# A change to a kernel

A Trainium2 kernel in Tile. Each change is traced through the code before it is run; then its result is given, and at the end why.

## The inputs

From the reference program:

~~~python
D_MODEL = 1024
BATCH = 1
SEQ = 1024
DEPTH = 1
DEC_BATCH = 8
DEC_SEQ = 4
PAST_LEN = 8192
PAGE_SIZE = 128
A_WIDTH = D_MODEL // 2
A_GROUPS = 4
A_GROUP_DIM = A_WIDTH // A_GROUPS
CHUNK = 128
B_HEADS = 8
HEAD_DIM = 64
B_WIDTH = B_HEADS * HEAD_DIM
KV_HEADS = 2
GQA = B_HEADS // KV_HEADS
BLOCK = 64
N_SELECT = 16
WINDOW = 512
CMP_HIDDEN = HEAD_DIM
N_KV_SLOTS = 6
N_PAGED_SLOTS = 4
QBLOCK = 128
D_FF = ((8 * D_MODEL // 3) + 127) // 128 * 128
CONV_W = 3
EPS = 1e-6
NEG = -1e30
FORCE_SCORE = 1e4
PAD_POS = -(2 ** 30)
KV_COLS = N_KV_SLOTS * KV_HEADS * HEAD_DIM
IN_COLS = 2 * A_WIDTH + B_WIDTH + KV_COLS + 3 * B_HEADS + 2 * D_MODEL
SPLIT_IDX = (2 * A_WIDTH, 2 * A_WIDTH + B_WIDTH, 2 * A_WIDTH + B_WIDTH + KV_COLS,
             2 * A_WIDTH + B_WIDTH + KV_COLS + 3 * B_HEADS)
kernel_name = "hybrid_gmlp_nsa_convffn_adaln_step"
~~~

The reference program's inputs, by name, type and shape:

~~~text
x_prompt: float32 [1, 1024, 1024]
x_sample: float32 [8, 4, 1024]
cache_kv: float32 [1, 640, 128, 4, 2, 64]
state_kv_win: float32 [1, 8, 512, 2, 2, 64]
state_ffn_conv: float32 [1, 8, 2, 5632]
page_table: int32 [8, 64]
c_prompt: float32 [1, 1024]
c_sample: float32 [8, 1024]
w_ada: float32 [1, 1024, 6144]
b_ada: float32 [1, 6144]
g_norm1: float32 [1, 1024]
w_in: float32 [1, 1024, 4376]
ln_v_g: float32 [1, 512]
ln_v_b: float32 [1, 512]
w_spatial: float32 [1, 4, 128, 128]
b_spatial: float32 [1, 4, 128]
cmp_pe: float32 [1, 2, 64, 64]
cmp_w1: float32 [1, 2, 64, 64, 64]
cmp_b1: float32 [1, 2, 64]
cmp_w2: float32 [1, 2, 64, 64]
cmp_b2: float32 [1, 2, 64]
w_branch_a: float32 [1, 512, 1024]
w_branch_b: float32 [1, 512, 1024]
w_out: float32 [1, 1024, 1024]
g_norm2: float32 [1, 1024]
w_up: float32 [1, 1024, 5632]
w_conv: float32 [1, 3, 5632]
b_conv: float32 [1, 5632]
w_down: float32 [1, 2816, 1024]
g_final: float32 [1024]
~~~

## The kernel

This version passes the check below. Parts that the changes do not touch are left out, as marked.

~~~python
# ... lines 1 to 4 stand in the diff
F32 = mybir.dt.float32
F32R = mybir.dt.float32r
BF = mybir.dt.bfloat16
I32 = mybir.dt.int32
AF = mybir.ActivationFunctionType
OP = mybir.AluOpType
AX = mybir.AxisListType
PSUM = bass.MemoryType.PSUM
R = 1056
NP = 1024
CH = ((0, 384), (384, 768), (768, 1056))
HR, HB = 528, 264
EPS = 1e-6
NEG = -1e30
AHEAD = 2
# ... lines 20 to 35 left out
            kw["bufs"] = bufs
        return self.pool.tile(shape, dt, **kw)
    def release(self):
        self.pool.release()
# ... lines 40 to 47 stand in the diff
    dram = TP(tc.alloc_tile_pool(name="dram", bufs=1, space=bass.MemoryType.DRAM))
    psum = TP(tc.alloc_tile_pool(name="psum", bufs=1, space=PSUM))
    def pA():
        return psum([128, 512], F32, "A", 3)
    def pT():
        return psum([128, 512], F32, "T", 2)
    def pO():
        return psum([128, 512], F32, "O", 1)
    def pU():
        return psum([128, 512], F32, "U", 2)
    C = new_pool("consts")
    C2 = new_pool("consts2", "right")
    S = new_pool("slots")
    NS = 24
    def slot(dt=F32):
        return S([128, R], dt, "S", NS)
    ident = C([128, 128])
    pool.memset(ident, 1.0)
    pool.affine_select(out=ident, in_=ident, pattern=[[-1, 128]], compare_op=OP.is_equal,
                       fill=0.0, base=0, channel_multiplier=1)
    identb = C2([128, 128], BF)
    dve.tensor_copy(identb, ident)
    ones = C([128, 1])
    pool.memset(ones, 1.0)
    maskb = C2([128, 256], BF)
# ... lines 73 to 77 left out
    rep = C2([128, 128])
# ... lines 79 to 82 left out
    cg4 = C2([128, 4])
# ... lines 84 to 86 left out
    cmp01 = C2([128, 8, 16], BF)
# ... lines 88 to 90 left out
    cmpadd = C2([128, 8, 16], BF)
# ... lines 92 to 112 left out
    grp = C2([128, 128])
# ... lines 114 to 116 left out
    new_win = C2([128, 2, 32], BF)
# ... lines 118 to 122 left out
    new_sel = C2([128, 8, 32], BF)
# ... lines 124 to 128 left out
    old_win = C2([128, 4])
# ... lines 130 to 135 left out
    bt_sel = C2([128, 2, 128])
# ... lines 137 to 149 left out
    W = new_pool("weights", "right")
# ... lines 151 to 179 left out
    WP = 524
    def ada_load(ch, raw, per, queue):
        tiles = []
        for p0 in range(0, 8, per):
            t = raw()
            queue.dma_start(t, A["w_ada"][ch][:, p0 * 512:(p0 + per) * 512])
            tiles.append(t)
        return tiles
    def ada_chunk(ch, tiles, per, own):
        ps = pU()
        for h in range(2):
            for g in range(4):
                k = 4 * h + g
                mm(ps[32 * g:32 * g + 32], sc[:, k], tiles[k // per][:, (k % per) * 512:(k % per + 1) * 512],
                   h == 0, h == 1)
        modev = own()
        copied = act.copy(modev, ps)
        pt = pT()
# ... lines 198 to 200 left out
        dve.tensor_tensor(mod[:, ch * 4:ch * 4 + 4], v[:, :, 0:9],
                          bada[:, ch * 4:ch * 4 + 4, None].to_broadcast([128, 4, 9]), op=OP.add)
# ... lines 203 to 208 left out
    def row_sums(pv, ts):
        w = ts[0].shape[1]
        for i in range(-(-w // 128)):
            n = min(128, w - 128 * i)
            for k, t in enumerate(ts):
                m = mm(pv[0:n, i:i + 1], t[:, 128 * i:128 * i + n], ones, k == 0, k == len(ts) - 1)
        return m
    def rstd_rows(acc, a, b, pv=None):
        w = b - a
        m1 = None
        if pv is None:
            pv = pT()
# ... lines 221 to 230 left out
        pr = pU()
        for i in range(nt):
            n = min(128, w - 128 * i)
            m2 = pe.transpose(pr[:, 128 * i:128 * i + n], y[0:n, i:i + 1].to_broadcast([n, 128]), ident[0:n, 0:n])
# ... lines 235 to 252 left out
    def split(t, hi, lo):
        act.copy(hi, t)
        dve.tensor_tensor(lo, t, hi.bitcast(F32), op=OP.subtract)
    RB = R0([128, R])
    def x_stats(c):
# ... lines 258 to 263 left out
        pv = pT()
        row_sums(pv, sq if c == 1 else sq[0:1])
        act.copy(RB[:, a:b], rstd_rows(None, a, b, pv)[0])
    def x_mult(c):
# ... lines 268 to 278 stand in the diff
        hi = W([128, WP], F32R, "hi", 4)[:, 0:n]
        lo = W([128, WP], F32R, "lo", 4)[:, 0:n]
        split(raw, hi, lo)
        return hi, lo
    def rows_weights(ch):
        return [wload(A["w_rows"][ch][:, p0 * 262:(p0 + 2) * 262], 524) for p0 in range(0, 8, 2)]
    x_load(1)
    x_load(2)
    half = lambda: slot()[:, 0:1024]
    early = {ch: ada_load(ch, half, 2, sync) for ch in (0, 2)}
    wr = rows_weights(2)
    early.update({ch: ada_load(ch, half, 2, sync) for ch in (1, 3)})
    for n, ch in enumerate((0, 2, 1, 3)):
# ... lines 292 to 294 left out
        ada_chunk(ch, early[ch], 2, lambda: slot()[:, 0:512])
    ptab = C2([8, 64], I32)
    act.dma_start(ptab, A["pt"])
    dve.tensor_scalar(ptab, ptab, 0, 639, op0=OP.max, op1=OP.min)
    w1s = [slot() for _ in range(4)]
    for i in range(4):
# ... lines 301 to 308 stand in the diff
    for h in range(2):
        act.dma_start(b2k[64 * h:64 * h + 64], A["b2"][0:64])
    b2v = C2([128, 2, 64])
# ... lines 312 to 315 left out
    hh = [slot(F32R) for _ in range(8)]
    hl = [slot(F32R) for _ in range(8)]
    def h_tile(k, a, b):
# ... lines 319 to 328 left out
        hi = act.copy(hh[k][:, a:b], t)
        return hi, (pool if k % 3 == 2 else dve).tensor_tensor(hl[k][:, a:b], t, hh[k][:, a:b].bitcast(F32),
                                                                 op=OP.subtract)
    def weights_t(src, K):
        hi, lo = [], []
        for p0 in range(0, K, 4):
            n = min(4, K - p0)
            a, b = wload(src[:, p0 * 128:(p0 + n) * 128], n * 128)
            for i in range(n):
                hi.append(a[:, i * 128:(i + 1) * 128])
                lo.append(b[:, i * 128:(i + 1) * 128])
        return hi, lo
    def products(w, xh, xl, a, b, evac, behind=()):
        ps = pA()[:, 0:b - a]
        K = len(xh)
        for k in reversed(range(K)):
            with ExitStack() as queue:
                for step, ins in behind:
                    if K - 1 - k >= step:
                        queue.enter_context(tc.issue_after(ins.ins))
# ... lines 349 to 354 left out
        for a, b in CH:
            products(w, xh, xl, a, b, evac)
    def after(t):
# ... lines 358 to 364 stand in the diff
            for i in range(2):
                hi.append(a[:, i * 262:(i + 1) * 262])
                lo.append(b[:, i * 262:(i + 1) * 262])
        banks = {}
# ... lines 369 to 382 stand in the diff
                    dve.tensor_copy(vn[tt][:, ch * 256:(ch + 1) * 256], ps[:, 0:256])
                else:
                    act.copy(vn[tt][:, ch * 256:(ch + 1) * 256], ps[:, 0:256])
                if ch == 1:
                    act.activation(vn[tt], vn[tt], AF.Gelu_apprx_tanh)
                continue
            rk = R1([128, 256], F32, "rk", 3)[0:n]
            act.copy(rk, ps[:, 0:256])
# ... lines 391 to 397 stand in the diff
                for be in range(2):
                    for dh in range(2):
                        (dve if dh else pool).tensor_copy(
                            xb[64 * dh:64 * dh + 64, :, :, 2 * tt + be, :].rearrange("p d s h -> p s h d"),
                            v[64 * be:64 * be + 64, :, :, dh, :])
    LATE = 9
    KC, VC = slot(), slot()
    kc_of = lambda b: KC[:, b * 128:(b + 1) * 128]
    vc_of = lambda b: VC[:, b * 128:(b + 1) * 128]
    def w1(d, s):
        return w1s[d // 8][:, (d % 8) * 128 + 64 * s:(d % 8) * 128 + 64 * s + 64]
    b1t = C2([128, 1])
    pages, starts, freed = ([], []), [], {}
    def load_pages(items, after=None, share=(1, 4, 6)):
        for n in range(0, len(items), 4):
            i = items[n][2]
            own = len(starts) % 8 in share
            queue, kind = (act, mybir.EngineType.Activation) if own else (sync, mybir.EngineType.SP)
# ... lines 416 to 420 left out
            with ExitStack() as order:
                if len(before) >= 2:
                    order.enter_context(tc.issue_after(before[-2].ins))
                if own and after is not None:
                    order.enter_context(tc.issue_after(after.ins))
                rs = load()
            for (dst, src, _), r in zip(items[n:n + 4], rs):
# ... lines 428 to 434 stand in the diff
        home = "b" if n >= LATE and n % 2 else "a"
        st = (R2B if home == "b" else PG)([128, 32, 256], F32, "st", 1)
        load_pages([(st[:, i], A["pcmp"], b * 64 + half * 32 + i) for i in range(32)], freed.get(home),
                   () if n == 5 else (1, 4, 6))
        paged[n] = st, home
    def compress(n):
        if n not in paged:
            compress_load(n)
        st, home = paged.pop(n)
# ... lines 444 to 467 stand in the diff
    xb = xc[:, :, :, 0:32].rearrange("p d s (n h) -> p d s n h", h=2)
    pool.tensor_copy(xc[:, :, :, 32], pec)
    for c in range(3):
        with behind(last):
            for k in range(8):
                last = h_tile(k, *CH[c])
        rows(2, [(tt, k) for h in (range(4), range(4, 8)) for tt in range(3 * c, 3 * c + 3) for k in h])
    R0.release()
    PG = new_pool("pages")
# ... lines 477 to 483 stand in the diff
    dve.memset(vcb, 0.0)
    ps = pU()
    for d in range(32):
        for s in range(2):
            mm(ps[64 * s:64 * s + 64, 0:33], w1(d, s), xc[:, d, s], d == 0, d == 31)
    dve.tensor_tensor(b1t, ps[:, 32:33], b1, op=OP.add)
    gp = R1([128, 32])
    act.activation(gp.rearrange("p (h n) -> p n h", h=2), ps[:, 0:32].rearrange("p (n h) -> p n h", h=2),
# ... lines 492 to 513 stand in the diff
    vn = [RV([128, 512]) for _ in range(8)] + [RV([32, 512])]
    lng = after(RV2([128, 512], F32, "sg", 2))
    lnb = after(RV2([128, 512], F32, "sg", 2))
    sync.dma_start(lng, bass.AP(tensor=A["ln"].tensor, offset=A["ln"].offset, ap=[[0, 128], [1, 512]]))
# ... lines 518 to 529 left out
        sync.dma_start(wsp4[4 * b:4 * b + 4], A["wspT"][0:4, :, 0:4])
    wsps = RV2([32, 4, 8, 4])
    for g in range(4):
        dve.tensor_tensor(wsps[:, g], wsp4[:, g, None, :].to_broadcast([32, 8, 4]),
# ... lines 534 to 546 stand in the diff
        n = 128 if tt < 8 else 32
        st = RV2([128, 6], F32, "bn", 2)[0:n]
        dve.bn_stats(st, vn[tt])
        dve.bn_aggr(mv[0:n, tt], st)
    vv = C2([128, 9])
    dve.tensor_scalar(vv, mv[:, :, 1], EPS, None, op0=OP.add)
    y = newton_rsqrt(vv, 9)
    for tt in range(9):
        n = 128 if tt < 8 else 32
        dve.tensor_scalar(vn[tt], vn[tt], mv[0:n, tt, 0:1], y[0:n, tt:tt + 1],
                          op0=OP.subtract, op1=OP.mult)
        dve.tensor_tensor(vn[tt], vn[tt], lng[0:n], op=OP.mult)
        dve.tensor_tensor(vn[tt], vn[tt], lnb[0:n], op=OP.add)
# ... lines 560 to 564 left out
    sig_d = dram([16, 128, R])
    stored = []
    def merge_gate(j, sg):
        dense(A["w_t"][10 + j], 8, hh, hl,
              lambda a, b, ps, sg=sg: act.activation(sg[:, a:b], ps, AF.Tanh, scale=0.5))
        dve.tensor_scalar(sg, sg, 0.5, 0.5, op0=OP.mult, op1=OP.add)
        stored.append(pool.dma_start(sig_d[j], sg))
        return sg
    ya_d = dram([4, 128, R])
    for j in range(4):
        u = slot()
        dense(A["w_t"][j], 8, hh, hl,
              lambda a, b, ps, u=u: act.activation(u[:, a:b], ps, AF.Gelu_apprx_tanh))
        for s in range(3):
            w = 512 if s < 2 else 32
            ps = pT()
# ... lines 581 to 588 left out
                mm(ps[:, 0:32], vn[8][:, 128 * j:128 * j + 128], wsps[:, j].rearrange("p b t -> p (b t)"), True, True)
                dve.tensor_tensor(tmp[:, 0:32].rearrange("p (b t) -> p b t", t=4),
                                  ps[:, 0:32].rearrange("p (b t) -> p b t", t=4),
                                  bsp[:, j, None, 0:4].to_broadcast([128, 8, 4]), op=OP.add)
# ... lines 593 to 600 stand in the diff
    QB = C2([128, 8, 2, 4, 4])
    dve.memset(QB, 0.0)
    k_new = C2([128, 2, 32])
    def query(j):
        q = slot()
        dense(A["w_t"][4 + j], 8, hh, hl,
              lambda a, b, ps, t=q: act.mul(t[:, a:b], ps, 0.125))
        for h in range(2):
            dve.tensor_copy(QB[64 * h:64 * h + 64, :, h, :, j],
                            q[64 * h:64 * h + 64, NP:R].rearrange("p (b t) -> p b t", t=4))
        pool.dma_start(q_d[j], q)
    def key(j):
        kr = slot()
        dense(A["w_t"][8 + j], 8, hh, hl, lambda a, b, ps, t=kr: act.copy(t[:, a:b], ps))
        dve.tensor_copy(k_new[:, j], kr[:, NP:R])
# ... lines 616 to 619 left out
    GR = C2([128, 2, 3])
    GS = C2([128, 8])
    MB = C2([128, 8, 32])
    YCW = C2([128, 2, 128])
    def small(w, tag, bufs):
        return C2([128, w], F32, tag, bufs)
    def block_softmax(gr, bank):
        pt = bank()
# ... lines 628 to 634 left out
        ps = bank()
# ... lines 636 to 649 left out
        pt = bank()
        mm(pt[:, 0:4], rep, g4, True, True)
        dve.tensor_copy(GS[:, 4 * gr:4 * gr + 4], pt[:, 0:4])
        pt = bank()
# ... lines 654 to 667 left out
    def block_values(gr, bank, p, MA):
        pt = bank()
        pe.transpose(pt[:, 0:128], p, ident)
        pct = small(128, "pa", 3)
        act.copy(pct, pt[:, 0:128])
        pt = bank()
        for i in range(4):
            for c in range(4):
                mm(pt[32 * c:32 * c + 32, 32 * i:32 * i + 32], ident[:, 32 * i:32 * i + 32],
                   MA[:, 32 * c:32 * c + 32], True, True)
        dve.tensor_copy(MB[:, 4 * gr:4 * gr + 4], pt[:, 0:128].rearrange("p (b n) -> p b n", n=32))
        po = bank()
        for i in range(4):
            mm(po[32 * i:32 * i + 32, 0:128], pct[:, 32 * i:32 * i + 32], vc_of(4 * gr + i), True, True)
        oc = small(128, "pa", 3)
        dve.tensor_scalar(oc, po[:, 0:128], GR[:, gr, 0:1], None, op0=OP.mult)
        return oc
    def block_turn(gr, bank, oc):
        pt = bank()
        mm(pt[:, 0:128], oc, ident, True, True)
        dve.tensor_copy(YCW[:, gr], pt[:, 0:128])
    blocks = {}
    def block_part(gr, n, bank):
        if n == 0:
            blocks[gr] = block_softmax(gr, bank)
        elif n == 1:
            p, g4 = blocks[gr]
            blocks[gr] = p, block_choice(gr, bank, p, g4)
        elif n == 2:
            blocks[gr] = block_values(gr, bank, *blocks[gr])
        else:
            block_turn(gr, bank, blocks.pop(gr))
    fill = [lambda j=j: query(j) for j in range(4)] + [lambda j=j: key(j) for j in range(2)]
    fill += [lambda j=j: merge_gate(j, slot()) for j in range(16)]
    fill = iter(fill)
    R2B = new_pool("r2b")
    for n in range(9, 14):
        for k in range(4):
# ... lines 706 to 713 stand in the diff
        f()
    for b in range(8):
        pool.dma_start(A["o_wsv"][b][508:512], vs_new[4 * b:4 * b + 4, 128:256])
    W.release()
    KX = new_pool("kx", "right")
    R3 = new_pool("r3", "right")
    KH, KL = [], []
    def key_tiles(j, anchor):
        k0, k1 = slot(F32R), slot(F32R)
        l0, l1 = slot(F32R), KX([128, NP], F32R) if j else slot(F32R)
        kr = slot()
        if anchor is not None:
            dve.tensor_copy(kr[0:1, 0:1], anchor[0:1, R - 1:R])
        sync.dma_start(kr[:, 0:NP], A["o_k"][j][:, 0:NP])
        f = kr[:, 0:NP]
        for h, k, l in ((0, k0, l0), (1, k1, l1)):
            own, other = slice(64 * h, 64 * h + 64), slice(64 - 64 * h, 128 - 64 * h)
            act.copy(k[own, 0:NP], f[own])
# ... lines 732 to 734 left out
        KH.append((k0, k1))
        KL.append((l0, l1))
    def queries(i, l):
        c0 = 128 * i
        qs = slot(F32R)
        dve.tensor_copy(qs[0:1, 0:1], l[0:1, 0:1].bitcast(F32))
        for j in range(4):
            q = qt[j][:, c0:c0 + 128]
            for h in range(2):
                own, other = slice(64 * h, 64 * h + 64), slice(64 - 64 * h, 128 - 64 * h)
                c = (4 * h + j) * 128
                act.copy(qs[own, c:c + 128], q[own])
                dve.tensor_tensor(qs[other, c:c + 128], q[own], qs[own, c:c + 128].bitcast(F32), op=OP.subtract)
        return qs
    qt = [slot() for _ in range(4)]
# ... lines 750 to 753 left out
    VV = [slot(), slot()]
    for i in range(2):
        sync.dma_start(VV[i][:, 0:1024].rearrange("p (k c) -> p k c", c=256),
# ... lines 757 to 764 stand in the diff
    uses = []
    def page_buffer():
        n = len(uses)
        uses.append(None)
        assert n < 4 or uses[n - 4] is not None
        return n, R3S([128, 4, 4, 256], F32, f"st{n % 4}", 1), uses[n - 4] if n >= 4 else None
    YS = R3([128, 8, 32])
    near = {}
    def near_scores(gr):
        use, st, _ = page_buffer()
        st = st.rearrange("p a b c -> p (a b c)")
        wk = st[:, 0:2048].rearrange("p (b n) -> p b n", b=4)
        wv = st[:, 2048:4096].rearrange("p (b k c) -> p b k c", b=4, c=128)
# ... lines 778 to 780 left out
        ps = pU()
# ... lines 782 to 784 left out
        pt = pU()
        for i in range(4):
            mm(pt[32 * i:32 * i + 32, 0:32], QB[:, 4 * gr + i].rearrange("p h t g -> p (h t g)"), k_new[:, 1], True, True)
        s = R3([128, 544], F32, "su", 2)
# ... lines 789 to 791 left out
        nm = R3([128, 1], F32, "sm1", 8)
        dve.tensor_reduce(nm, s, axis=AX.X, op=OP.max, negate=True)
        su = R3([128, 1], F32, "sm1", 8)
# ... lines 795 to 797 left out
        near[gr] = use, wv, s
    def near_turn(gr):
        use, wv, s = near[gr]
        pst = R3([128, 640], F32, "pst", 2)
        pt = pU()
        for k in range(4):
            pe.transpose(pt[:, 128 * k:128 * k + 128], s[:, 128 * k:128 * k + 128], ident)
# ... lines 805 to 810 stand in the diff
        use, wv, pst = near.pop(gr)
        po = pU()
        for k in range(4):
# ... lines 814 to 820 stand in the diff
        mm(pt[:, 0:128], ow, ident, True, True)
        dve.tensor_tensor(YCW[:, gr], YCW[:, gr], pt[:, 0:128], op=OP.add)
    sel_state = {}
    def sel_scores(n):
        b, u = n // 4, n % 4
        if u == 0:
            sel_state[b] = (R3([128, 4], F32, "nm4", 2), R3([128, 4], F32, "s4", 2), [])
        nm4, s4, outs = sel_state[b]
        qb = QB[:, b].rearrange("p h t g -> p (h t g)")
        use, st, after = page_buffer()
        load_pages([(st[:, c, k], A["psel"], b * 64 + 16 * c + 4 * u + k) for c in range(4) for k in range(4)],
                   after, (3, 7))
        s = R3([128, 544], F32, "su", 2)
        w = 512
        if u == 0:
            w = 544
            pt = pU()
            for c in range(4):
                mm(pt[32 * c:32 * c + 32, 0:32], qb, k_new[:, 0], True, True)
            dve.tensor_tensor(s[:, 512:544], pt[:, 0:32], new_sel[:, b], op=OP.add)
        ps = pU()
        for c in reversed(range(4)):
            mm(ps[32 * c:32 * c + 32], qb, st[:, c, :, 0:128], True, True)
        dve.tensor_tensor(s[:, 0:512].rearrange("p (n i) -> p n i", i=64), ps.rearrange("p (n i) -> p n i", i=64),
                          MB[:, b, 8 * u:8 * u + 8, None].to_broadcast([128, 8, 64]), op=OP.add)
        dve.tensor_reduce(nm4[:, u:u + 1], s[:, 0:w], axis=AX.X, op=OP.max, negate=True)
        act.activation(s[:, 0:w], s[:, 0:w], AF.Exp, bias=nm4[:, u:u + 1], accum_out=s4[:, u:u + 1])
        return use, st, s
    def sel_turn(n, s):
        pst = R3([128, 640], F32, "pst", 2)
        pt = pU()
        for k in range(4):
            pe.transpose(pt[:, 128 * k:128 * k + 128], s[:, 128 * k:128 * k + 128], ident)
        dve.tensor_copy(pst[:, 0:512], pt)
# ... lines 855 to 861 stand in the diff
        po = pU()
        for k in range(4):
            for c in range(4):
# ... lines 865 to 871 stand in the diff
    def sel_merge(b):
        nm4, s4, outs = sel_state[b]
        nl = R3([128, 1], F32, "sm1", 8)
        dve.tensor_reduce(nl, nm4, axis=AX.X, op=OP.min)
        n4 = R3([128, 4], F32, "sm4", 4)
        dve.tensor_scalar(n4, cg4, nl, None, op0=OP.mult)
        pt = pU()
        mm(pt[:, 0:4], rep, n4, True, True)
        nM = R3([128, 1], F32, "sm1", 8)
        dve.tensor_reduce(nM, pt[:, 0:4], axis=AX.X, op=OP.min)
        f = R3([128, 4], F32, "sm4", 4)
        act.activation(f, nm4, AF.Exp, scale=-1.0, bias=nM)
        sf = R3([128, 4], F32, "sm4", 4)
        dve.tensor_tensor(sf, s4, f, op=OP.mult)
        su = R3([128, 1], F32, "sm1", 8)
        dve.tensor_reduce(su, sf, axis=AX.X, op=OP.add)
        pt = pU()
        mm(pt[:, 0:1], rep, su, True, True)
        r = R3([128, 1], F32, "sm1", 8)
        dve.reciprocal(r, pt[:, 0:1])
        dve.tensor_scalar(f, f, r, GS[:, b:b + 1], op0=OP.mult, op1=OP.mult)
        o = outs[0]
        dve.tensor_scalar(o, o, f[:, 0:1], None, op0=OP.mult)
        for i in range(1, 4):
            dve.scalar_tensor_tensor(o, outs[i], f[:, i:i + 1], o, op0=OP.mult, op1=OP.add)
        pt = pU()
        mm(pt[:, 0:32], o, rep[:, 0:32], True, True)
        dve.tensor_copy(YS[:, b], pt[:, 0:32])
    ada_next = iter(range(4, 12))
    def ada_late():
        ch = next(ada_next)
        use, st, _ = page_buffer()
        st = st.rearrange("p a b c -> p (a b c)")
        for p0 in (0, 2048):
            sync.dma_start(st[:, p0:p0 + 2048], A["w_ada"][ch][:, p0:p0 + 2048])
        uses[use] = ada_chunk(ch, [st], 8, lambda: R3([128, 544], F32, "su", 2)[:, 0:512])
    def v_of(kt, branch, h):
        c0 = (kt % 4) * 256 + branch * 128 + 64 * h
        return VV[kt // 4][:, c0:c0 + 64]
    def qtile(i):
        qs = q_first if i == TILES[0] else queries(i, KL[1][0])
        c0 = 128 * i
        ps = pT()
        for j in range(4):
            mm(ps[:, 32 * j:32 * j + 32], qt[j][:, c0:c0 + 128], kcb.rearrange("p h n -> p (h n)"), True, True)
        s = R3([128, 8, 16], F32, "cs", 2)
        dve.tensor_tensor(s, ps[:, 0:128].rearrange("p (a n) -> p a n", n=16),
                          cmpadd[:, i, None, :].to_broadcast([128, 8, 16]), op=OP.add)
        m = R3([128, 8], F32, "cm", 4)
# ... lines 921 to 924 left out
        z = R3([128, 8], F32, "cm", 4)
# ... lines 926 to 931 left out
        pt = pT()
        pe.transpose(pt[:, 0:128], s.rearrange("p a n -> p (a n)"), ident)
        ct = R3([128, 128], F32, "ct", 2)
        act.copy(ct, pt[:, 0:128])
        return qs, ct
    def scores(qs, h, j, branch, segs, masks):
        hd = 4 * h + j
        ps = pA()
        kh, kl = KH[branch][h], KL[branch][h]
# ... lines 941 to 955 left out
    def attend(i, j, qs):
# ... lines 957 to 971 left out
        m8 = R3([128, 2, 2, 2], F32, "m8a", 4)
        s8 = R3([128, 2, 2, 2], F32, "s8a", 4)
        tiles, chunks = {}, []
        for branch, parts, kts in ((0, sel, [(k, 128 * k) for k in range(i + 1)]), (1, win, wt)):
            for h in range(2):
                if h == 0 or np_ == 2:
                    S1 = slot()
                P = S1[:, 512 * h:512 * h + 512] if np_ == 1 else S1
                w = 0
                for c, (sg, mk) in enumerate(parts):
                    bk = scores(qs, h, j, branch, sg, mk)
                    n = bk.shape[1]
                    nm = m8[:, branch, h, c:c + 1]
                    dve.tensor_reduce(nm, bk, axis=AX.X, op=OP.max, negate=True)
                    act.activation(P[:, w:w + n], bk, AF.Exp, bias=nm, accum_out=s8[:, branch, h, c:c + 1])
                    chunks.append((P[:, w:w + n], branch, h, c))
                    for kt, k0 in kts:
                        if w <= k0 < w + n:
                            tiles.setdefault((branch, c, kt), []).append((P, k0, v_of(kt, branch, h)))
                    w += n
        gate = G[:, i, 8:24].rearrange("p (b h g) -> p b h g", b=2, h=2)[:, :, :, j]
        r = R3([128, 2, 2], F32, "r4", 4)
        f = R3([128, 2, 2, 2], F32, "f4", 4)
# ... lines 995 to 1004 left out
            dve.reciprocal(r, s8[:, :, :, 0])
            dve.tensor_tensor(f[:, :, :, 0], r, gate, op=OP.mult)
        for e, (P, branch, h, c) in zip(SCALE[np_], chunks):
# ... lines 1008 to 1031 stand in the diff
        if n < len(units):
            i, j = units[n]
            if j == 0:
                tile_of[i] = qtile(i)
            state[n] = attend(i, j, tile_of[i][0])
# ... lines 1037 to 1055 stand in the diff
    ya, ah, al = [], [], []
    def ya_load():
        for i in (0, 2):
            use, st, _ = page_buffer()
            st = st.rearrange("p a b c -> p (a b c)")[:, 0:2 * R].rearrange("p (j r) -> p j r", r=R)
            sync.dma_start(st, ya_d[i:i + 2].rearrange("j p r -> p j r"))
            ya.extend([st[:, 0], st[:, 1]])
            uses[use] = ()
        use, st, _ = page_buffer()
        st = st.rearrange("p a b c -> p (a b c)").rearrange("p (m c) -> p m c", c=512)
        sync.dma_start(st, A["w_ba"].rearrange("m p c -> p m c"))
        return st
    def ya_split(j):
        a, l = slot(F32R), slot(F32R)
        split(ya[j], a, l)
        ah.append(a)
        al.append(l)
    for n in range(len(units) + AHEAD + 1):
        attend_n(n)
        if n in (0, 3):
            near_scores(n // 3)
        elif n in (1, 4):
# ... lines 1078 to 1097 stand in the diff
            wba = ya_load()
    for gr in range(2):
        for j in range(4):
            for h in range(2):
# ... lines 1102 to 1108 left out
    for m in range(8):
# ... lines 1110 to 1113 left out
        dve.tensor_copy(t[0:1, 0:1], al[3].bitcast(F32)[0:1, R - 1:R])
# ... lines 1115 to 1118 left out
        ma.append(t)
    R3S.release()
    R3.release()
    KX.release()
    C2.release()
    W = new_pool("weights3", "right")
# ... lines 1125 to 1128 left out
    def weights(src, K, late=lambda t: t):
        w = [], []
        for k in range(0, K, 4):
            hi, lo = parts(raw_load(src[:, 128 * k:128 * min(k + 4, K)], late))
            w[0].extend(hi)
            w[1].extend(lo)
        return w
    def parts(x):
        n = x.shape[1]
        hi, lo = (W([128, 512], F32R, tag, 4)[:, 0:n] for tag in ("hi", "lo"))
        split(x, hi, lo)
        return [[t[:, c:c + 128] for c in range(0, n, 128)] for t in (hi, lo)]
    N2 = new_pool("n2")
    R4 = new_pool("r4")
    for j in range(4):
        a, l = slot(F32R), slot(F32R)
        split(qt[j], a, l)
        yh.append(a)
        yl.append(l)
    mh = [R4([128, R], F32R) for _ in range(8)]
    ml = [R4([128, R], F32R) for _ in range(8)]
    late = []
    for m in range(8):
        t = slot()
        dve.tensor_copy(t[0:1, 0:1], yl[3].bitcast(F32)[0:1, R - 1:R])
        sync.dma_start(t, sig_d[8 + m])
        def evac(a, b, ps, t=t, m=m):
            ins = dve.tensor_tensor(t[:, a:b], t[:, a:b], ps, op=OP.mult)
            pool.tensor_tensor(t[:, a:b], ma[m][:, a:b], t[:, a:b], op=OP.add)
            late.append(lambda: split(t[:, a:b], mh[m][:, a:b], ml[m][:, a:b]))
            if len(late) > 1:
                with tc.issue_after(ins.ins):
                    late.pop(0)()
        dense(A["w_bb"][m], 4, yh, yl, evac, weights)
    late.pop()()
    gate1, gate2 = mod[:, 16:24], mod[:, 40:48]
    def residual(x, f, gate, a, b, ps, base):
        e = min(b, NP)
        dve.scalar_tensor_tensor(x[:, a:e], ps[:, 0:e - a], gate[:, f, 0:1], base[:, a:e], op0=OP.mult, op1=OP.add)
        if b > NP:
            t = C([128, 8, 4], F32, "rt", 2)
            dve.tensor_tensor(t, ps[:, NP - a:R - a].rearrange("p (b t) -> p b t", t=4),
                              gate[:, f, 1:9, None].to_broadcast([128, 8, 4]), op=OP.mult)
            dve.tensor_tensor(x[:, NP:R].rearrange("p (b t) -> p b t", t=4),
                              base[:, NP:R].rearrange("p (b t) -> p b t", t=4), t, op=OP.add)
# ... lines 1174 to 1184 left out
    x1 = [slot() for _ in range(8)]
    x1_d = dram([8, 128, R])
# ... lines 1187 to 1217 left out
    RU = 1074
# ... lines 1219 to 1223 left out
    def half_products(w, x, banks, behind=()):
        steps = list(behind)
        for c in range(2):
            with ExitStack() as queue:
# ... lines 1228 to 1230 left out
                for k in range(4):
                    hi, lo = (x[k][:, HR * i + HB * c:HR * i + HB * c + HB] for i in range(2))
# ... lines 1233 to 1259 left out
    def first_products(j, behind=()):
# ... lines 1261 to 1267 left out
    def pair_weights(j):
# ... lines 1269 to 1272 left out
        t0, t1 = (R5B([128, RU], F32, "acc", 2) if j == 0 else slot() for _ in range(2))
# ... lines 1274 to 1282 left out
    def pair(j, cst, raws, sums, add_up, begun=None):
# ... lines 1284 to 1304 left out
        def add(up, half, banks, other=None):
# ... lines 1306 to 1311 left out
        w2 = parts(s2)
# ... lines 1313 to 1340 left out
    def turned(x, t):
# ... lines 1342 to 1387 left out
    def ff_pair(c):
        (a, b), k0 = CH[c], len(ff[c])
        w = b - a
        for k in (k0, k0 + 1):
            home = (0 if k < 6 else 1, 2 if k < 6 else 0 if k < 16 else 1, 0 if k < 6 else 1 if k < 16 else 2)[c]
            t = R6([128, 768], F32R, "ff", 16) if home == 1 else R6B([128, 768], F32R, "ff", 6) if home else slot(F32R)
            hi, lo = t[:, 0:w], t[:, 384:384 + w]
# ... lines 1395 to 1399 left out
    def down(m, f, ps, k0, k1, behind=()):
# ... lines 1401 to 1426 left out
    for n, (a, b) in enumerate(CH):
# ... lines 1428 to 1432 left out
        banks = {}
# ... lines 1434 to 1479 left out
def layouts(np, i):
# ... lines 1481 to 1491 left out
    def stat(a):
        K, M = a.shape
# ... lines 1494 to 1496 left out
    data = [v[:, 0:256], v[:, 256:512], kv[:, 0:256], np.concatenate([kv[:, 384:512], kv[:, 640:768]], 1)]
# ... lines 1498 to 1529 left out
def kernel(**inputs):
# ... lines 1531 to 1544 left out
    rows, kt = r["o_rows"], r["o_k"]
# ... lines 1546 to 1555 left out
~~~

## The check

Each version is built for the chip and then run in the instruction-level simulator with its race detector on. The run must end, and the outputs must be finite and agree with the reference within bounds. A version can fail by a data race, a semaphore race, a deadlock, NaN or inf, wrong values, a read of memory that it has not written, or a refusal by the build. The simulator fills memory that was never written with NaN and refuses most reads of bytes that still belong to an earlier tile. Tile gives a tile its slot at its first write; tiles of one tag take their slots in the order in which the code first writes them, while other ready work may be reordered; a deadlock over slots is found when the kernel is built.

## Change 1, to the kernel above

~~~diff
--- before.py
+++ after.py
@@ -1,4 +1,4 @@
-from contextlib import ExitStack
+from contextlib import ExitStack, contextmanager
 import concourse.bass as bass
 import concourse.tile as tile
 from concourse import mybir
@@ -40,8 +40,22 @@
 def step_kernel(tc, A):
     nc = tc.nc
     sync, act, dve, pool, pe = nc.sync, nc.scalar, nc.vector, nc.gpsimd, nc.tensor
+    early_pe = []
     def mm(out, lhsT, rhs, start, stop):
-        return pe.matmul(out, lhsT, rhs, start=start, stop=stop)
+        if not early_pe:
+            return pe.matmul(out, lhsT, rhs, start=start, stop=stop)
+        with tc.high_priority(), behind(early_pe[-1]):
+            return pe.matmul(out, lhsT, rhs, start=start, stop=stop)
+    @contextmanager
+    def front(ins=()):
+        early_pe.append(ins)
+        yield
+        early_pe.pop()
+    def behind(ins):
+        queue = ExitStack()
+        for i in ins:
+            queue.enter_context(tc.issue_after(i.ins))
+        return queue
     def new_pool(name, side=None):
         kw = {} if side is None else {"side": side}
         return TP(tc.alloc_tile_pool(name=name, bufs=1, reuse_waits="tile", **kw))
@@ -268,11 +282,6 @@
         a, b = CH[c]
         for k in range(8):
             (pool if k % 3 == 2 else dve).tensor_tensor(xs[k][:, a:b], xs[k][:, a:b], RB[:, a:b], op=OP.mult)
-    def behind(ins):
-        queue = ExitStack()
-        for i in ins:
-            queue.enter_context(tc.issue_after(i.ins))
-        return queue
     def wload(src, n):
         raw = W([128, WP], F32, "raw", RAWS)[:, 0:n]
         wq.dma_start(raw, src)
@@ -301,8 +310,10 @@
         sync.dma_start(w1s[i][:, 0:1024], A["w1"][:, i * 8:(i + 1) * 8].rearrange("p d c -> p (d c)"))
     pec = R1([128, 32, 2])
     act.dma_start(pec, A["pe"])
-    w2 = C2([128, 64])
-    act.dma_start(w2, A["w2"])
+    w2 = C2([128, 2, 64])
+    dve.memset(w2, 0.0)
+    for s in range(2):
+        act.dma_start(w2[64 * s:64 * s + 64, s], A["w2"][64 * s:64 * s + 64])
     b1 = C2([128, 1])
     act.dma_start(b1, A["b1"])
     b2k = C2([128, 1])
@@ -358,7 +369,8 @@
         dve.tensor_copy(t[0:1, 0:1], G[0:1, 6, 12:13])
         return t
     G = C2([128, 9, 24])
-    vs_new = C2([32, 256])
+    vs_new = C2([128, 256])
+    dve.memset(vs_new, 0.0)
     def rows(ch, steps=[(tt, k) for tt in range(9) for k in range(8)]):
         hi, lo = [], []
         for a, b in wr:
@@ -369,14 +381,16 @@
         for tt, k in steps:
             n = 128 if tt < 8 else 32
             c0 = tt * 128
+            x0 = min(c0, R - 128)
             if k == 0:
-                banks[tt] = pA()[0:n, 0:262]
+                banks[tt] = pA()[:, 0:262]
             ps = banks[tt]
-            mm(ps, hh[k][:, c0:c0 + n], hi[k], k == 0, False)
-            mm(ps, hh[k][:, c0:c0 + n], lo[k], False, False)
-            mm(ps, hl[k][:, c0:c0 + n], hi[k], False, k == 7)
+            mm(ps, hh[k][:, x0:x0 + 128], hi[k], k == 0, False)
+            mm(ps, hh[k][:, x0:x0 + 128], lo[k], False, False)
+            mm(ps, hl[k][:, x0:x0 + 128], hi[k], False, k == 7)
             if k < 7:
                 continue
+            ps = ps[c0 - x0:128]
             dve.tensor_copy(G[0:n, tt, 6 * ch:6 * ch + 6], ps[:, 256:262])
             if ch < 2:
                 if ch == 0 and tt in VD:
@@ -391,7 +405,7 @@
             pool.dma_start(A["o_rows"][ch - 2][c0:c0 + n], rk)
             if ch == 3:
                 if tt == 8:
-                    dve.tensor_copy(vs_new, rk)
+                    dve.tensor_copy(vs_new[0:32], rk)
                 continue
             if tt < 8:
                 v = rk.rearrange("p (s h e d) -> p s h e d", s=2, h=2, e=2)
@@ -428,7 +442,7 @@
                 d = queue.dma_start(dst, src[bass.ds(r, 1)].rearrange("g p c -> p (g c)"))
             before.append(d)
             starts.append(d)
-    hidden = {}
+    hidden = []
     paged = {}
     def compress_load(n):
         b, half = n // 2, n % 2
@@ -444,24 +458,28 @@
         ps = pU()
         for d in range(32):
             for s in range(2):
-                mm(ps[64 * s:64 * s + 64, 0:128], w1(d, s),
-                   st[:, :, s * 128 + 4 * d:s * 128 + 4 * d + 4], d == 0, d == 31)
-        hidden[n] = ps, home
-    def compress_end(n):
-        b, half = n // 2, n % 2
-        ps, home = hidden.pop(n)
+                m = mm(ps[64 * s:64 * s + 64, 0:128], w1(d, s),
+                       st[:, :, s * 128 + 4 * d:s * 128 + 4 * d + 4], d == 0, d == 31)
+            if d == 0 and hidden:
+                compress_end(m)
+        return n, ps, home
+    def compress_act(n, ps, home):
         g = PG([128, 2, 64], F32, "g", 1)
         freed[home] = act.activation(g.rearrange("p h n -> p n h"), ps[:, 0:128].rearrange("p (n h) -> p n h", h=2),
                                      AF.Gelu_apprx_tanh, bias=b1t)
+        hidden.append((n, g))
+    def compress_end(m=None):
+        n, g = hidden.pop()
+        b, half = n // 2, n % 2
+        q0 = 64 * half
         pt = pU()
-        for h in range(2):
-            mm(pt[64 * h:64 * h + 64, 0:64], w2[0:64], g[0:64, h], True, True)
+        with behind([m] if m else []):
+            for h in range(2):
+                mm(pt[64 * h:64 * h + 64, 0:64], w2[:, 0], g[:, h], True, True)
+            for h in range(2):
+                mm(pt[q0:q0 + 64, 64 + 64 * h:128 + 64 * h], g[:, h], w2[:, 1], True, True)
         dve.tensor_scalar(kc_of(b)[:, 64 * half:64 * half + 64], pt[:, 0:64], b2k, None, op0=OP.add)
-        pt = pU()
-        q0 = 64 * half
-        for h in range(2):
-            mm(pt[q0:q0 + 64, 64 * h:64 * h + 64], g[64:128, h], w2[64:128], True, True)
-        dve.tensor_tensor(vc_of(b)[q0:q0 + 64], pt[q0:q0 + 64, 0:128],
+        dve.tensor_tensor(vc_of(b)[q0:q0 + 64], pt[q0:q0 + 64, 64:192],
                           b2v[q0:q0 + 64].rearrange("p h d -> p (h d)"), op=OP.add)
     last = []
     xc = R1([128, 32, 2, 33])
@@ -477,7 +495,7 @@
     with behind(last):
         wr = rows_weights(3)
     rows(3, [(tt, k) for tt in range(5) for k in range(8)])
-    compress(0)
+    first = compress(0)
     kcb = C2([128, 2, 16])
     dve.memset(kcb, 0.0)
     vcb = C2([128, 4, 128])
@@ -492,22 +510,21 @@
                    AF.Gelu_apprx_tanh, bias=b1t)
     pt = pT()
     for h in range(2):
-        mm(pt[64 * h:64 * h + 64, 0:16], w2[0:64], gp[0:64, 16 * h:16 * h + 16], True, True)
+        mm(pt[64 * h:64 * h + 64, 0:16], w2[0:64, 0], gp[0:64, 16 * h:16 * h + 16], True, True)
     for h in range(2):
         dve.tensor_scalar(kcb[64 * h:64 * h + 64, h], pt[64 * h:64 * h + 64, 0:16],
                           b2k[64 * h:64 * h + 64], None, op0=OP.add)
     pt = pT()
-    mm(pt[0:32, 0:64], gp[64:128], w2[64:128], True, True)
+    mm(pt[0:32, 0:64], gp[64:128], w2[64:128, 1], True, True)
     vt = R1([32, 64])
     dve.tensor_tensor(vt, pt[0:32, 0:64], b2v[0:32, 0], op=OP.add)
     for j in range(4):
         dve.tensor_tensor(vcb[32 * j:32 * j + 32, j].rearrange("p (h d) -> p h d", h=2),
                           vt[:, None, :].to_broadcast([32, 2, 64]), hblk, op=OP.mult)
-    compress_end(0)
+    compress_act(*first)
     rows(3, [(tt, k) for tt in range(5, 9) for k in range(8)])
     wr = rows_weights(0)
-    compress(1)
-    compress_end(1)
+    compress_act(*compress(1))
     R1.release()
     RV = new_pool("rv", "right")
     RV2 = new_pool("rv2", "right")
@@ -534,13 +551,11 @@
                           tri32[0:32].rearrange("p (b t) -> p b t", t=4), op=OP.mult)
     for ch in range(2):
         rows(ch, [(tt, k) for tt in range(5) for k in range(8)])
-        compress(2 + 2 * ch)
-        compress_end(2 + 2 * ch)
+        compress_act(*compress(2 + 2 * ch))
         rows(ch, [(tt, k) for tt in range(5, 9) for k in range(8)])
         if ch == 0:
             wr = rows_weights(1)
-            compress(3)
-            compress_end(3)
+            compress_act(*compress(3))
     mv = RV2([128, 9, 2])
     dve.memset(mv, 1.0)
     for tt in range(9):
@@ -593,8 +608,7 @@
             uc = u[:, 512 * s:512 * s + w]
             pool.tensor_tensor(uc, uc, tmp[:, 0:w], op=OP.mult)
         sync.dma_start(ya_d[j], u)
-        compress(5 + j)
-        compress_end(5 + j)
+        compress_act(*compress(5 + j))
     RV2.release()
     RV.release()
     q_d = dram([4, 128, R])
@@ -706,8 +720,7 @@
             next(fill)()
             if n > 10 and k % 2 == 0 and n < 13:
                 block_part(0, 2 * (n - 11) + k // 2, pT)
-        compress(n)
-        compress_end(n)
+        compress_act(*compress(n))
     for n in (14, 15):
         compress_load(n)
     for f in fill:
@@ -757,8 +770,8 @@
                        A["o_rows"][1][512 * i:512 * i + 512].rearrange("(k p) c -> p k c", p=128))
     q_first = queries(TILES[0], KL[0][0])
     for n in (14, 15):
-        compress(n)
-        compress_end(n)
+        compress_act(*compress(n))
+    compress_end()
     R2B.release()
     PG.release()
     R3S = new_pool("r3s")
@@ -805,6 +818,7 @@
         act.copy(pst[:, 0:512], pt)
         pt = pU()
         pe.transpose(pt[0:32, 0:128], s[:, 512:544], ident)
+        pool.memset(pst[:, 512:640], 0.0)
         dve.tensor_copy(pst[0:32, 512:640], pt[0:32, 0:128])
         near[gr] = use, wv, pst
     def near_values(gr):
@@ -814,7 +828,7 @@
             for i in range(4):
                 mm(po[32 * i:32 * i + 32, 0:128], pst[:, 128 * k + 32 * i:128 * k + 32 * i + 32], wv[:, i, k], k == 0, False)
         for i in range(4):
-            mm(po[32 * i:32 * i + 32, 0:128], pst[0:32, 512 + 32 * i:544 + 32 * i], vs_new[:, 128:256], False, True)
+            mm(po[32 * i:32 * i + 32, 0:128], pst[:, 512 + 32 * i:544 + 32 * i], vs_new[:, 128:256], False, True)
         ow = R3([128, 128], F32, "ou", 5)
         uses[use] = act.copy(ow, po[:, 0:128])
         pt = pU()
@@ -855,7 +869,8 @@
         if n % 4 == 0:
             pt = pU()
             pe.transpose(pt[0:32, 0:128], s[:, 512:544], ident)
-            dve.tensor_copy(pst[0:32, 512:640], pt[0:32, 0:128])
+            pool.memset(pst[:, 512:544], 0.0)
+            dve.tensor_copy(pst[0:32, 512:544], pt[0:32, 0:32])
         return pst
     def sel_values(n, use, st, pst):
         b, u = n // 4, n % 4
@@ -865,7 +880,7 @@
                 mm(po[32 * c:32 * c + 32, 0:128], pst[:, 128 * k + 32 * c:128 * k + 32 * c + 32],
                    st[:, c, k, 128:256], k == 0, k == 3 and not (u == 0 and c == 0))
         if u == 0:
-            mm(po[0:32, 0:128], pst[0:32, 512:544], vs_new[:, 0:128], False, True)
+            mm(po[0:32, 0:128], pst[:, 512:544], vs_new[:, 0:128], False, True)
         o = R3([128, 128], F32, "ou", 5)
         uses[use] = act.copy(o, po[:, 0:128])
         sel_state[b][2].append(o)
@@ -1008,24 +1023,38 @@
             fc = f[:, branch, h, c:c + 1]
             (dve if e == "d" else pool).tensor_scalar(P, P, fc, None, op0=OP.mult)
         return tiles
-    def combine(i, j, tiles, ct):
+    def turn(tiles):
+        by = {}
+        for (branch, c, kt), hs in tiles.items():
+            for h, (P, k0, v) in enumerate(hs):
+                by.setdefault((branch, h), {})[k0] = P, v
+        order = []
+        for branch in range(2):
+            n = len(by[branch, 0])
+            cuts = [(k, min(4, n - k)) for k in range(0, n, 4)]
+            for k, w in cuts:
+                sides = [(0, 1)] if w < 3 else [(0,), (1,)]
+                for hs in sides:
+                    pt = pT()
+                    for a, h in enumerate(hs):
+                        for b in range(w):
+                            P = by[branch, h][128 * (k + b)][0]
+                            c = 128 * (a * w + b)
+                            pe.transpose(pt[:, c:c + 128], P[:, 128 * (k + b):128 * (k + b) + 128], ident)
+                    for a, h in enumerate(hs):
+                        P = by[branch, h][128 * k][0]
+                        act.copy(P[:, 128 * k:128 * (k + w)], pt[:, 128 * a * w:128 * (a + 1) * w])
+                order.extend((branch, 128 * (k + b)) for b in range(w))
+        return [[(h, *by[branch, h][k0], k0) for h in (1, 0)] for branch, k0 in reversed(order)]
+    def values(i, j, blocks, ct):
         po = pO()[:, 0:128]
         mm(po, vcb[:, j], ct, True, False)
-        todo = sorted(tiles.items(), key=lambda x: x[0][:2])
-        for t0 in range(0, len(todo), 2):
-            two = todo[t0:t0 + 2]
-            pt = pT()
-            for a, (_, hs) in enumerate(two):
-                for h, (P, c, v) in enumerate(hs):
-                    pe.transpose(pt[:, 256 * a + 128 * h:256 * a + 128 * h + 128], P[:, c:c + 128], ident)
-            n = 256 * len(two)
-            pp = R3([128, 512], F32, "pp", 2)
-            act.copy(pp[:, 0:n], pt[:, 0:n])
-            for a, (_, hs) in enumerate(two):
-                for h, (P, c, v) in enumerate(hs):
-                    mm(po[64 * h:64 * h + 64], v, pp[:, 256 * a + 128 * h:256 * a + 128 * h + 128],
-                       False, t0 + a == len(todo) - 1)
+        with front():
+            for n, hs in enumerate(blocks):
+                for h, P, v, k0 in hs:
+                    m = mm(po[64 * h:64 * h + 64], v, P[:, k0:k0 + 128], False, n == len(blocks) - 1)
         dve.tensor_copy(qt[j][:, 128 * i:128 * i + 128], po)
+        return m
     units = [(i, j) for i in TILES for j in range(4)]
     tile_of, state = {}, {}
     def attend_n(n):
@@ -1037,19 +1066,20 @@
     def combine_n(n):
         if 0 <= n < len(units):
             i, j = units[n]
-            combine(i, j, state.pop(n), tile_of[i][1])
+            return [values(i, j, turn(state.pop(n)), tile_of[i][1])]
+        return []
     held, turned = {}, {}
-    def sel_first(m):
-        if 0 < m <= 32:
-            turned[m - 1] = sel_turn(m - 1, held[m - 1][2])
-        if 0 <= m < 32:
-            held[m] = sel_scores(m)
-    def sel_second(m):
-        if 0 < m <= 32:
-            use, st, _ = held.pop(m - 1)
-            sel_values(m - 1, use, st, turned.pop(m - 1))
-            if m % 4 == 0:
-                sel_merge(m // 4 - 1)
+    def sel_step(m, ins):
+        with front(ins):
+            if m < 32:
+                held[m] = sel_scores(m)
+            if m:
+                use, st, _ = held.pop(m - 1)
+                sel_values(m - 1, use, st, turned.pop(m - 1))
+        if m and m % 4 == 0:
+            sel_merge(m // 4 - 1)
+        if m < 32:
+            turned[m] = sel_turn(m, held[m][2])
     work = [i + 1 + min(i + 1, 5) + 6 for i, _ in units]
     due = [33 * sum(work[0:n + 1]) // sum(work) for n in range(len(units))] + [33] * (AHEAD + 1)
     m = 0
@@ -1078,20 +1108,17 @@
             near_turn(n // 3)
         mine = range(m, due[n])
         m = max(m, due[n])
-        for k in mine[0:1]:
-            sel_first(k)
         if n >= len(units):
             for j in range(4)[2 * (n - len(units)):2 * (n - len(units)) + 2]:
                 ya_split(j)
-        combine_n(n - AHEAD)
+        ins = combine_n(n - AHEAD)
         if n in (1, 5):
             near_values(n // 5)
         if 1 <= n <= 4:
             block_part(1, n - 1, pU)
         for k in mine:
-            if k > mine[0]:
-                sel_first(k)
-            sel_second(k)
+            sel_step(k, ins)
+            ins = []
         if n % 4 == 1 and n < 32:
             ada_late()
         if n == len(units) - 1:
~~~

### Trace

1. Hunks in order.
   - Import of `contextmanager`.
   - `mm` gains a path with `tc.high_priority()` and `behind`; new list `early_pe`, new `front`; `behind` moves up.
   - `w2` goes from [128, 64] to [128, 2, 64], with a memset and two DMAs.
   - `vs_new` goes from 32 to 128 partitions, with a memset.
   - `rows`: the last tile multiplies 128 rows and keeps `ps[c0 - x0:128]`.
   - `compress` is split: `compress_act`, and `compress_end` run inside the next `compress`; tags U and "g", list `hidden`.
   - The call sites of `compress`; a final `compress_end()`.
   - `near_turn`, `near_values`, `sel_turn`, `sel_values`: contraction padded to 128 with zeroed `pst`.
   - `combine` becomes `turn` and `values`; tag "pp" goes, and P is transposed in place.
   - `sel_first` and `sel_second` become `sel_step`, placed after `combine_n`.

2. `mm`: `early_pe` is empty outside `front`, so the plain path runs. `front()` pushes `()`, which makes the list nonempty, and `behind(())` is an empty stack. `front(ins)` holds a list of at most one matmul. `behind` is a closure defined before any `mm` call. The added edges run from an earlier matmul to later ones on the same engine, so they follow code order.

3. `w2`: the memset covers both planes; the DMAs write `w2[0:64, 0]` and `w2[64:128, 1]`. Zeros therefore sit in `w2[64:128, 0]` and `w2[0:64, 1]`. The chunk of `pec` reads `w2[0:64, 0]` and `w2[64:128, 1]`, which are the loaded halves. C2 grows by 256 bytes per partition; the total cannot be formed from the printed lines. `vs_new` keeps its bytes per partition, because a tile of fewer partitions reserves them on all 128.

4. `rows`, tt=0: c0=0, x0=0, and `ps[0:128]` is as before. tt=7: c0=896, x0=896. tt=8: c0=1024, x0=928, so columns 928..1055 are multiplied and `ps[96:128]` holds rows 1024..1055. Are columns 928..1023 of `hh` written by then? For `rows(2, ...)`, tt=8 falls in c=2, after `h_tile(k, *CH[2])` has covered 768..1056. The 32-partition source starts on quadrant 96 and the destinations at 0; the PSUM read is element aligned. `rk` is [32, 256] and `vn[8]` is [32, 512], matching the slice. The new `vs_new[0:32]` copy follows its memset.

5. `compress`. Trip 0: `hidden` is empty, so `m` is unused. `compress_act(*first)` writes g(0) and appends it. Trip 1: at d=0, after s=1, `compress_end(m)` pops (0, g), takes a second U tile and is queued behind `m`. The two U slots are ps(1) and pt(0); pt(0) is released by two DVE reads that need nothing from ps(1). Could "g", with one buffer, block? g(1) is written in `compress_act(1)`, after the readers of g(0) were traced; those readers wait on nothing of g(1). In trip 0 the `pec` product takes the second U slot while ps(0) is held, and DVE and ACT release it.

6. Values in `compress_end`: `w2[:, 0]` against `g[:, h]` sums 128 rows, of which the V half meets zeros; the V product mirrors it. Both operands are fully written, since the activation covers all 128 partitions of `ps`. The four products share a bank, each with start and stop. The Trainium skill's PSUM page says a `first_mm` clears bits, not data, so finished neighbours keep their values. DVE reads `pt[q0:q0 + 64, 64:192]`, exactly the columns 64..191 written.

7. Is a block of KC or VC read before its delayed end? `block_part(0, 0)` runs at n=11 and needs b 0..3, that is n≤7; by then `compress(10)` has ended 9. `block_part(1, ...)` runs in the attend loop, after `compress(15)` ended 14 and the final `compress_end()` ended 15. `PG.release()` and `R2B.release()` come after that call. R1 is released before g(1) is consumed, but g lives in PG, and `b1t`, `w2`, `b2k`, `b2v` in C2.

8. `pst`. `near_turn` writes 0:512, clears 512:640 on all partitions, then fills 0:32. `sel_turn` clears and fills 512:544; `pt[0:32, 0:32]` is the c=0 part, the only one `sel_values` uses at u=0. The contraction rows 32..127 are 0 against rows of `vs_new` that are 0, so no NaN enters. GpSimd touches SBUF only.

9. `turn`. For i=7, branch 0: n=8, cuts (0,4) and (4,4), each head separate, 512 columns per T bank. With w=1 or 2 both heads share one bank, at most 4 blocks. For w=3 each head has 384 columns. `act.copy` of `128 * a * w` onward returns each head to its own P. The in-place write comes after the transposes that read those columns; Tile orders that hazard. `hs` has head 0 first because `attend` loops h outside. Branch 1 needs offsets 0, 128, ...; `wt` stands in left-out lines and is not guessed at.

10. `values`: the first matmul covers all 128 partitions with start; later ones accumulate per head with stop on the last block. Can high priority move them ahead of the start? They write the same PSUM tile, and Tile tracks that dependency; TensorE matmuls complete in program order by the Trainium skill's TensorE page. The tuple `(h, P, v, k0)` matches its unpacking.

11. Slots: P is now held to the matmuls, not only to the transposes. `turn` and `values` take no S tile, so a waiting `attend` does not stand in front of the release through that tag. T tiles are released by a copy into an existing tile. Removing "pp" frees 4096 bytes in R3.

12. `sel_step`, taking work for i=7 first, as an example: due 1, 2, 4, 5, 6, 8. Page buffers: near 0, sel0 1, sel1 2, ada 3, sel2 4, sel3 5, near 6, sel4 7, sel5 8, sel6 9, sel7 10. Buffer 4 needs `uses[0]`, set by `near_values(0)` at n=1; buffer 5 needs `uses[1]`, set by values(0) in step 1; buffer 10 needs `uses[6]`, set before it at n=5. The assertion holds. A middle trip m=16 runs scores(16), values(15), merge(3), turn(16). The last trip m=32 runs values(31) and merge(7), before `ya_load`.

13. Two-buffer tags. "su": s(m) is taken in scores and released by turn(m) in the same step, so near's s may hold the other. "pst": T(k), then near's tile; values(k) frees T(k) before T(k+1). "nm4" and "s4": two batches at most. "ou": four plus one.

14. Weighing: no fault has been found. The remaining risks are a slot cycle under the new priorities, the extra 256 bytes of C2, and the unseen window offsets. The riskiest new access is the delayed `compress_end` together with the in-place transpose of P; the former is closed by the bare `compress_end()` before `PG.release()`, the latter by the copy tracing after its transposes. The forecast is a pass.

Verdict before the run: it passes the check (chance of passing: 77 in 100).

### Result

The version passed the check. It also gave the right result on a Trainium2 chip.

## Why change 1 passed

A near version read memory that it had not written, or went out of bounds:

~~~text
RuntimeError: Attempt to read data for sbuf tensor t174_611 (id: 165) accessed memory that's uninitialized
~~~

From that version to this one:

~~~diff
--- before.py
+++ after.py
@@ -463,4 +463,6 @@
             if d == 0 and hidden:
                 compress_end(m)
+        return n, ps, home
+    def compress_act(n, ps, home):
         g = PG([128, 2, 64], F32, "g", 1)
         freed[home] = act.activation(g.rearrange("p h n -> p n h"), ps[:, 0:128].rearrange("p (n h) -> p n h", h=2),
@@ -494,5 +496,5 @@
         wr = rows_weights(3)
     rows(3, [(tt, k) for tt in range(5) for k in range(8)])
-    compress(0)
+    first = compress(0)
     kcb = C2([128, 2, 16])
     dve.memset(kcb, 0.0)
@@ -520,7 +522,8 @@
         dve.tensor_tensor(vcb[32 * j:32 * j + 32, j].rearrange("p (h d) -> p h d", h=2),
                           vt[:, None, :].to_broadcast([32, 2, 64]), hblk, op=OP.mult)
+    compress_act(*first)
     rows(3, [(tt, k) for tt in range(5, 9) for k in range(8)])
     wr = rows_weights(0)
-    compress(1)
+    compress_act(*compress(1))
     R1.release()
     RV = new_pool("rv", "right")
@@ -549,9 +552,9 @@
     for ch in range(2):
         rows(ch, [(tt, k) for tt in range(5) for k in range(8)])
-        compress(2 + 2 * ch)
+        compress_act(*compress(2 + 2 * ch))
         rows(ch, [(tt, k) for tt in range(5, 9) for k in range(8)])
         if ch == 0:
             wr = rows_weights(1)
-            compress(3)
+            compress_act(*compress(3))
     mv = RV2([128, 9, 2])
     dve.memset(mv, 1.0)
@@ -606,5 +609,5 @@
             pool.tensor_tensor(uc, uc, tmp[:, 0:w], op=OP.mult)
         sync.dma_start(ya_d[j], u)
-        compress(5 + j)
+        compress_act(*compress(5 + j))
     RV2.release()
     RV.release()
@@ -718,5 +721,5 @@
             if n > 10 and k % 2 == 0 and n < 13:
                 block_part(0, 2 * (n - 11) + k // 2, pT)
-        compress(n)
+        compress_act(*compress(n))
     for n in (14, 15):
         compress_load(n)
@@ -768,5 +771,5 @@
     q_first = queries(TILES[0], KL[0][0])
     for n in (14, 15):
-        compress(n)
+        compress_act(*compress(n))
     compress_end()
     R2B.release()
~~~

The most breakable place is the bias of the hidden activation. `AF.Gelu_apprx_tanh, bias=b1t` reads `b1t`, and its only printed write is `dve.tensor_tensor(b1t, ps[:, 32:33], b1, op=OP.add)`. That write needs the `pec` product, which is coded after `compress(0)`.

This version splits the products from the activation. `first = compress(0)` issues the page loads and the matmuls but no activation, and `compress_act(*first)` stands after the `b1t` write, so Tile orders a write before the read. The kernel before the change was protected the same way: its activation sat in `compress_end(0)`, placed after that write.

In the near version the activation stood inside `compress`, so `compress(0)` read `b1t` before any instruction had written it. No semaphore mends that, since Tile takes dependencies in the order of the code. The message "accessed memory that's uninitialized" fits; it names only `t174_611`, an SBUF tensor, and `b1t` is the only SBUF input of the moved activation. All later calls come after the write, so only the first one differs in effect.

The rule comes from the code's order and the message. On a chip the near version would likely add stale bytes as bias for the first half; not run.

The trace in hindsight. The forecast was right. Steps 5 and 7 decided it on `compress`, but neither asked whether `b1t` is written before the first `compress_act`; step 7 only places it in C2. The closest approach is step 5's remark that the `pec` product takes the second U slot while ps(0) is held, which is the window in which `b1t` gets made.

Recounted: due 1, 2, 4, 5, 6, 8, page buffers 0 to 10, columns 64..191, and 4096 bytes for "pp" all hold. Step 12 assumed the left-out TILES, step 9 left `wt` open, and step 10 rested on priority behaviour that the code does not show. The pass settles the slot-cycle, C2-space and window-offset doubts for this build.

To carry over. When a change moves an activation earlier or splits a helper around it, check for its first call that each operand, the per-partition bias included, already has a writer earlier in the code.
